# A change to a kernel

A Trainium2 kernel in Tile. Each change is traced through the code before it is run; then its result is given, and at the end why.

## The inputs

From the reference program:

~~~python
D_MODEL = 1024
BATCH = 1
SEQ = 256
DEPTH = 2
CHUNK = 64
N_MIXERS = 2
D_FF = 2816
S5_WIDTH = D_MODEL
S5_GROUP_CH = 16
S5_GROUPS = S5_WIDTH // S5_GROUP_CH
S5_STATE = 64
DT_MIN = 0.001
DT_MAX = 0.1
GMLP_BLOCK = 128
GMLP_WIDTH = D_MODEL
GMLP_HEADS = 8
GMLP_HEAD_CH = GMLP_WIDTH // GMLP_HEADS
DN_ALPHA = (2.0 * DEPTH) ** 0.25
DN_BETA = (8.0 * DEPTH) ** -0.25
LN_EPS = 1e-5
N_S5_LAYERS = (DEPTH + 1) // 2
N_GMLP_LAYERS = DEPTH // 2
kernel_name = "hybrid_s5_gmlp_macaron_deepnorm"
~~~

The reference program's inputs, by name, type and shape:

~~~text
x: float32 [1, 256, 1024]
ln_g: float32 [2, 3, 1024]
ln_b: float32 [2, 3, 1024]
ffn_w_in: float32 [2, 2, 1024, 5632]
ffn_w_out: float32 [2, 2, 2816, 1024]
s5_w_in: float32 [1, 1024, 1024]
s5_a_re: float32 [1, 64, 64]
s5_a_im: float32 [1, 64, 64]
s5_log_dt: float32 [1, 64]
s5_b_re: float32 [1, 64, 64, 16]
s5_b_im: float32 [1, 64, 64, 16]
s5_c_re: float32 [1, 64, 16, 64]
s5_c_im: float32 [1, 64, 16, 64]
s5_d: float32 [1, 1024]
s5_w_glu: float32 [1, 1024, 1024]
s5_b_glu: float32 [1, 1024]
s5_w_out: float32 [1, 1024, 1024]
g_w_in: float32 [1, 1024, 2048]
g_b_in: float32 [1, 2048]
g_ln_g: float32 [1, 1024]
g_ln_b: float32 [1, 1024]
g_w_s: float32 [1, 8, 128, 128]
g_b_s: float32 [1, 8, 128]
g_w_out: float32 [1, 1024, 1024]
~~~

## The kernel

This version passes the check below. Parts that the changes do not touch are left out, as marked.

~~~python
import math
from contextlib import ExitStack
import concourse.bass as bass
import concourse.tile as tile
from concourse import mybir
from concourse.masks import make_identity
from concourse._compat import with_exitstack
F32 = mybir.dt.float32
F32R = mybir.dt.float32r
I32 = mybir.dt.int32
AF = mybir.ActivationFunctionType
ALU = mybir.AluOpType
PSUM = bass.MemoryType.PSUM
P = 128
D = 1024
KD = D // P
SEQ = 256
DFF = 2816
FC = 256
NCH = DFF // FC
ALPHA = math.sqrt(2.0)
EPS = 1e-5
HEADS = 8
PAIRS = 32
CT = 8
T = 4
NS = SEQ // T
TWO_PI = (6.28125, 0.0019350051879882812, 3.019916050561733e-07)
LN2 = (0.693359375, -2.12194440e-4)
ROUND = 1.5 * 2.0 ** 23
SUB = 2048
SUBS = (("ffn", 0, 0), ("s5", 0, 1), ("ffn", 0, 2), ("ffn", 1, 0), ("gmlp", 1, 1), ("ffn", 1, 2))
# ... lines 33 to 39 stand in the diff
        self.specs, self.raws, self.parts = [], {}, {}
# ... lines 41 to 46 stand in the diff
    def load(self):
        i = self.n_loaded
        raw = self.raw_pool.tile([P, SUB], F32, tag="raw", name=f"raw{i}")
        for dst, src in self.specs[i]:
            self.nc.sync.dma_start(out=dst(raw), in_=src)
        self.raws[i] = raw
        self.n_loaded += 1
    def next_block(self):
        i = self.n_split
        if i == self.n_loaded:
            self.load()
        raw = self.raws.pop(i)
        hi = self.split_pool.tile([P, SUB], F32R, tag="hi", name=f"hi{i}")
        lo = self.split_pool.tile([P, SUB], F32R, tag="lo", name=f"lo{i}")
        self.parts[i] = (hi, lo)
        self.n_split += 1
        return raw, hi, lo
    def split(self, pieces=1, eng=None):
        nc = self.nc
        eng = eng or [nc.vector]
        raw, hi, lo = self.next_block()
        w = SUB // pieces
        for p in range(pieces):
            s = slice(p * w, (p + 1) * w)
            nc.scalar.copy(hi[:, s], raw[:, s])
            eng[p % len(eng)].tensor_tensor(lo[:, s], raw[:, s], hi[:, s].bitcast(F32), op=ALU.subtract)
    def split_pieces(self, n):
        nc = self.nc
        raw, hi, lo = self.next_block()
        def piece(p):
            s = slice(p * SUB // n, (p + 1) * SUB // n)
            nc.scalar.copy(hi[:, s], raw[:, s])
            nc.vector.tensor_tensor(lo[:, s], raw[:, s], hi[:, s].bitcast(F32), op=ALU.subtract)
        return piece
    def split_slowly(self):
        nc = self.nc
        raw, hi, lo = self.next_block()
        nc.scalar.copy(hi, raw)
        def rest(p):
            s = slice(p, p + SUB // 2)
# ... lines 87 to 89 left out
        return [lambda p=p: rest(p) for p in (0, SUB // 2)]
    def fill(self):
        end = len(self.specs) if self.limit is None else self.limit
        while self.n_loaded < end and self.n_loaded - self.n_split < N_RAW:
            self.load()
    def tick(self, n=1, pieces=1, eng=None):
# ... lines 96 to 99 left out
        if self.background:
            self.background.pop(0)()
# ... lines 102 to 106 left out
    def done(self, i):
        self.parts.pop(i)
        self.n_done += 1
@with_exitstack
def hybrid(ctx: ExitStack, tc: tile.TileContext, a: dict, out: bass.AP, subs=SUBS):
    nc = tc.nc
    pool = lambda name, bufs, **kw: ctx.enter_context(tc.tile_pool(name=name, bufs=bufs, **kw))
# ... lines 114 to 119 left out
    ln_p = pool("ln", 1)
# ... lines 121 to 132 left out
    ws = Stream(nc, raw_p, split_p)
    def transpose_split(src, hi, lo, n, perm=False):
        ps = mm_p.tile([P, 512], F32, tag="mm", name="tps")
        for j in range(n):
            nc.tensor.transpose(ps[:, j * P:(j + 1) * P], src[:, j * P:(j + 1) * P], ident)
        v = ps[:, :n * P].rearrange("p (n t) -> p n t", n=n)
        if perm:
            v = v.rearrange("p n (k t) -> p n t k", t=T)
            hi, lo = (x.rearrange("p n (t k) -> p n t k", t=T) for x in (hi, lo))
        nc.scalar.copy(hi, v)
# ... lines 143 to 156 left out
    def load_ln(li, si, eng):
        g = ln_p.tile([P, D], F32, tag="gam", name="gam")
        b = ln_p.tile([P, D], F32, tag="bet", name="bet")
# ... lines 160 to 162 left out
    def rstd_of(mv, eps):
        rstd = st_p.tile([P, 2], F32, tag="rstd", name="rstd")
        nc.gpsimd.tensor_scalar(rstd[:, 0:1], mv[:, 1:2], eps, 1.0, op0=ALU.add, op1=ALU.mult)
        nc.gpsimd.tensor_tensor(rstd[:, 1:2], rstd[:, 0:1], mhalf, op=ALU.pow)
        return rstd[:, 1:2]
    def normalize(dst, src, mv, rstd, g, b):
        for n in range(2):
            s = slice(512 * n, 512 * n + 512)
            nc.vector.scalar_tensor_tensor(src[:, s], in0=src[:, s], scalar=mv[:, 0:1], in1=g[:, s], op0=ALU.subtract, op1=ALU.mult)
        for n in range(2):
            s = slice(512 * n, 512 * n + 512)
            nc.vector.scalar_tensor_tensor(dst[:, s], in0=src[:, s], scalar=rstd, in1=b[:, s], op0=ALU.mult, op1=ALU.add)
    def layernorm(t, acc, gb, hscale, eps):
        r = ln_p.tile([P, D], F32, tag="r", name="r", bufs=2)
        st = st_p.tile([P, 2, 6], F32, tag="bst", name="bst")
        for n in range(2):
            s = slice(512 * n, 512 * n + 512)
            nc.vector.scalar_tensor_tensor(r[:, s], in0=h[t][:, s], scalar=hscale, in1=acc[n], op0=ALU.mult, op1=ALU.add)
# ... lines 181 to 184 left out
    def add_cols(w, col, width):
        ids = []
        for kh in range(2):
            src = w[512 * kh:512 * kh + 512, col:col + width].rearrange("(k p) n -> p k n", p=P)
            ids.append(ws.add((lambda raw: raw.rearrange("p (k n) -> p k n", k=4), src)))
        return ids
    def add_rows(w, row):
        src = w[row:row + 256, :].rearrange("(k p) n -> p k n", p=P)
        return ws.add((lambda raw: raw.rearrange("p (k n) -> p k n", k=2), src))
    def in_mm(ids, t, ps, ks):
        for k in ks:
            wh, wl = ws.get(ids[k // 4])
            s = slice(512 * (k % 4), 512 * (k % 4) + 512)
            mm3(ps, xth[t][:, k], xtl[t][:, k], wh[:, s], wl[:, s], k == 0, k == KD - 1)
    def done(ids):
        for i in ids:
            ws.done(i)
    def new_acc():
        return [acc_p.tile([P, 512], F32, tag="acc", name="acc") for _ in range(2)]
    def close(li, si, acc, blocks, mm, gb, hscale, eps, last):
        for t in range(2):
            for j, b in enumerate(blocks):
# ... lines 207 to 210 left out
                if t == 1:
                    ws.done(b)
                    if j == 0:
                        ws.tick(1, 2, [nc.gpsimd, nc.vector])
                elif j < len(blocks) - 1:
                    ws.tick()
            if t == 1 and not last:
                ws.tick(1, 2, [nc.gpsimd, nc.vector])
# ... lines 219 to 223 left out
    def plan_ffn(li, fi, fine):
        w_in, w_out = a["ffn_w_in"][li, fi], a["ffn_w_out"][li, fi]
        ids = {"in": {}, "out": {}}
        def add_in(c):
            ids["in"][c] = []
            for kh in range(2):
                parts = []
                step = 1 if fine and c == 0 else 4
                for k in range(0, 4, step):
                    row = 512 * kh + P * k
                    src = w_in[row:row + P * step, :].rearrange("(k p) (g n) -> p k g n", p=P, g=2)[:, :, :, c * FC:c * FC + FC]
                    dst = lambda raw, k=k, step=step: raw.rearrange("p (k g n) -> p k g n", k=4, g=2)[:, k:k + step]
                    if step == 1:
                        parts.append((lambda raw, dst=dst: dst(raw)[:, 0], src[:, 0]))
                    else:
                        for g in range(2):
                            parts.append((lambda raw, dst=dst, g=g: dst(raw)[:, :, g], src[:, :, g]))
                if step == 1 and kh == 0:
                    parts[2:2] = [(lambda raw: h[1], a["x"][0, P:2 * P, :])]
                ids["in"][c].append(ws.add(*parts))
        add_in(0)
        add_in(1)
        for c in range(2, NCH):
            add_in(c)
            ids["out"][c - 2] = add_rows(w_out, (c - 2) * FC)
        for c in (NCH - 2, NCH - 1):
            ids["out"][c] = add_rows(w_out, c * FC)
        return ids
    def ffn(ids, li, si, first, last):
# ... lines 253 to 259 left out
        def finish_g():
            while pend:
                c, t, g = pend.pop(0)
# ... lines 263 to 265 left out
                for m in range(2):
                    hi, lo = (new_gt(c, m)[:, j, P * t:P * t + P] for j in range(2))
                    nc.scalar.copy(hi, ps[:, m])
# ... lines 269 to 275 left out
        def step_in(c, t):
# ... lines 277 to 280 left out
            ws.tick()
# ... lines 282 to 285 left out
            ws.tick()
        def chunk_in(c):
            for m in range(2):
                ps = mm_p.tile([P, 2, SEQ], F32, tag="mm", name="ips")
                for g in range(2):
                    for k in range(KD):
                        wh, wl = ws.get(ids["in"][c][k // 4])
                        s = slice(512 * (k % 4) + FC * g + P * m, 512 * (k % 4) + FC * g + P * m + P)
                        mm3t(ps[:, g], wh[:, s], wl[:, s], k, k == 0, k == KD - 1)
                    if (m, g) == (1, 1):
                        done(ids["in"][c])
                    if g:
                        act_t(c, m, ps)
                    if (m, g) == (0, 1):
                        finish_g()
                    ws.tick()
        def act_t(c, m, ps):
            sgg = g_p.tile([P, 2, SEQ], F32, tag="sgg", name="sgg")
            sg, g = sgg[:, 0], sgg[:, 1]
            x = new_gt(c, m)
            nc.scalar.activation(sg, ps[:, 0], AF.Silu)
            nc.vector.tensor_tensor(g, ps[:, 1], sg, op=ALU.mult)
            nc.scalar.copy(x[:, 0], g)
            nc.vector.tensor_tensor(x[:, 1], g, x[:, 0].bitcast(F32), op=ALU.subtract)
        def start_in():
            ps = [mm_p.tile([P, 512], F32, tag="mm", name="ips") for _ in range(2)]
            mm = lambda t, k: in_mm(ids["in"][0], t, ps[t], [k])
            make_xt(0, parts=[0])
            split = ws.split_pieces(4)
            split(0)
            make_xt(0, parts=[1])
            mm(0, 0)
            split(1)
            make_xt(1)
            mm(0, 1)
            for k in range(2):
                mm(1, k)
            for k in range(2, 4):
# ... lines 324 to 329 stand in the diff
                for t in range(2):
                    mm(t, 4 + k)
                if k >= 2:
                    ws.tick(0)
            ws.fill()
            ws.tick(2)
            for t in range(2):
                in_act(0, t, ps[t])
            done(ids["in"][0])
        def mm_out(c, t, n, kt, ps):
            gh, gl = (gts[c, kt][:, j, P * t:P * t + P] for j in range(2))
            wh, wl = ws.get(ids["out"][c])
            s = slice(D * kt + 512 * n, D * kt + 512 * n + 512)
            mm3(ps, gh, gl, wh[:, s], wl[:, s], c == 0 and kt == 0, c == NCH - 1 and kt == 1)
        def step_out(c, t):
            if c == 0:
                acc[t] = new_acc()
            for kt in range(2):
                for n in range(2):
                    mm_out(c, t, n, kt, acc[t][n])
            if t == 1:
                ws.done(ids["out"][c])
            ws.tick()
        if first:
            start_in()
            chunk_in(1)
        else:
            step_in(0, 0)
            step_in(1, 0)
            make_xt(1)
            step_in(0, 1)
# ... lines 361 to 367 stand in the diff
                step_out(c - 2, 1)
        c0 = NCH - 3
        close(li, si, acc, [ids["out"][c] for c in range(c0, NCH)], lambda j, t, n, kt, ps: mm_out(c0 + j, t, n, kt, ps),
              gb, 2 * ALPHA, 4 * EPS, last)
    def close_mixer(ids, li, si, operand, gb, hscale, eps, last):
        def mm(j, t, n, kt, ps):
            wh, wl = ws.get(ids[j])
            k = 2 * j + kt
            s = slice(D * kt + 512 * n, D * kt + 512 * n + 512)
            mm3(ps, *operand(k, t), wh[:, s], wl[:, s], k == 0, k == KD - 1)
        acc = [new_acc(), new_acc()]
        for t in range(2):
            for n, kt in [(0, 0), (0, 1), (1, 0), (1, 1)]:
                mm(0, t, n, kt, acc[t][n])
        ws.done(ids[0])
        ws.tick()
        close(li, si, acc, ids[1:], lambda j, *args: mm(j + 1, *args), gb, hscale, eps, last)
    def plan_gmlp():
        cols = [add_cols(a["g_w_in"][0], c, 512) for c in (1024, 1536, 0, 512)]
        return cols, [add_rows(a["g_w_out"][0], 256 * b) for b in range(4)]
    def load_gmlp(pool):
        row = lambda ap: ap.broadcast_to([P, ap.shape[-1]])
        b_v = pool.tile([P, D], F32, name="b_v")
        nc.gpsimd.dma_start(out=b_v, in_=row(a["g_b_in"][0:1, D:2 * D]))
        vg = pool.tile([P, D], F32, name="vg")
        nc.gpsimd.dma_start(out=vg, in_=row(a["g_ln_g"][0:1, :]))
        vb = pool.tile([P, D], F32, name="vb")
        nc.gpsimd.dma_start(out=vb, in_=row(a["g_ln_b"][0:1, :]))
        b_u = load_column(pool, a["g_b_in"][0, 0:D], "b_u")
        b_s = pool.tile([P, HEADS, P], F32, name="b_s")
        nc.gpsimd.dma_start(out=b_s.rearrange("p h i -> p (h i)"), in_=row(a["g_b_s"].rearrange("o h i -> o (h i)")))
        w_s = pool.tile([P, HEADS, P], F32, name="w_s")
        nc.gpsimd.dma_start(out=w_s, in_=a["g_w_s"][0].rearrange("h i j -> i h j"))
        w_st = pool.tile([P, HEADS, P], F32, name="w_st")
        return b_v, vg, vb, b_u, b_s, w_s, w_st
    def prepare_gmlp(par):
        w_s, w_st = par[5:]
        for q in range(2):
# ... lines 406 to 408 left out
            nc.scalar.copy(w_st[:, 4 * q:4 * q + 4], ps.rearrange("p (h i) -> p h i", h=4))
        nc.gpsimd.memset(w_st[64:128, :, 0:64], 0.0)
    def gmlp(plan, par, pool, li, si, first, last):
        cols, rows = plan
        b_v, vg, vb, b_u, b_s, _, w_st = par
        v = [pool.tile([P, D], F32, name=f"v{t}") for t in range(2)]
        u = [pool.tile([P, SEQ], F32, name=f"u{h}") for h in range(HEADS)]
        def step_v(c, t):
            ps = mm_p.tile([P, 512], F32, tag="mm", name="zps")
            in_mm(cols[c], t, ps, range(4))
            ws.tick()
# ... lines 420 to 422 left out
            ws.tick()
            return c, t, ps
        def act_v(c, t, ps):
            z = v[t][:, 512 * c:512 * c + 512]
            nc.vector.tensor_tensor(z, ps, b_v[:, 512 * c:512 * c + 512], op=ALU.add)
            nc.scalar.activation(z, z, AF.Gelu_apprx_tanh)
        def step_u(hd):
            ids = cols[2 + hd // 4]
            ps = mm_p.tile([P, SEQ], F32, tag="mm", name="zps")
            for k in range(KD):
                wh, wl = ws.get(ids[k // 4])
# ... lines 434 to 438 left out
            ws.tick()
# ... lines 440 to 446 left out
        def spatial(hd):
# ... lines 448 to 451 left out
            for j in range(2):
                us = u[hd + j].rearrange("p (t i) -> p t i", t=2)
                x = g_p.tile([P, 2, P], F32, tag="sgg", name="x")
                nc.vector.tensor_tensor(x, ps[:, j], b_s[:, hd + j].unsqueeze(1).broadcast_to([P, 2, P]), op=ALU.add)
                nc.vector.tensor_tensor(us, us, x, op=ALU.mult)
        gated = []
        def split_g(hd):
            x = (gt_p if hd < 7 else g_p).tile([P, 2, SEQ], F32R, tag="gt" if hd < 7 else "sgg", name="gated")
            nc.scalar.copy(x[:, 0], u[hd])
# ... lines 461 to 473 left out
            if hd >= 4:
                spatial(2 * hd - 8)
                for x in range(2):
                    split_g(2 * hd - 8 + x)
        close_mixer(rows, li, si, lambda k, t: [gated[k][:, j, P * t:P * t + P] for j in range(2)], gb, ALPHA, EPS, last)
    def load_column(pool, src, name):
        t = pool.tile([P, CT], F32, name=name)
        with nc.allow_non_contiguous_dma(reason="1024 values, transposed"):
            nc.sync.dma_start(out=t, in_=src.rearrange("(j p) -> p j", p=P))
        return t
    def plan_s5():
        cols = [add_cols(a["s5_w_in"][0], c, 512) for c in (0, 512)]
        glu = [add_rows(a["s5_w_glu"][0], 256 * b) for b in range(4)]
        return cols, glu, [add_rows(a["s5_w_out"][0], 256 * b) for b in range(4)]
    def prepare_s5(sm, qp, dram):
        V, G, A = nc.vector, nc.gpsimd, nc.scalar
        MUL, ADD, SUB, MAX, MIN = ALU.mult, ALU.add, ALU.subtract, ALU.max, ALU.min
        small = lambda name: sm.tile([P, PAIRS], F32, tag="sm", name=name, bufs=8)
        both = lambda name: sm.tile([P, 2, PAIRS], F32, tag="pr", name=name, bufs=2)
        big = lambda name, shape: qp.tile(shape, F32, tag="q", name=name)
        over = lambda x, n: x.unsqueeze(len(x.shape)).broadcast_to([*x.shape, n])
        twice = lambda x: x.unsqueeze(1).broadcast_to([x.shape[0], 2, *x.shape[1:]])
        def tt(o, x, y, op, e=V):
            e.tensor_tensor(o, x, y, op=op)
            return o
        def ts(o, x, s1, op0, s2=None, op1=None, e=V):
            if op1 is None:
                s2, op1 = 1.0, MUL
            e.tensor_scalar(o, x, s1, s2, op0=op0, op1=op1)
            return o
        def stt(o, x, s, op0, y, op1):
            V.scalar_tensor_tensor(o, in0=x, scalar=s, in1=y, op0=op0, op1=op1)
            return o
# ... lines 507 to 513 stand in the diff
            tt(q, x, twice(y[:, 1]), MUL)
            tt(o[:, 0], p[:, 0], q[:, 1], SUB)
            tt(o[:, 1], p[:, 1], q[:, 0], ADD)
        def loads():
            x = val["raw"] = big("s5a", [PAIRS, 4, P])
            for j, nm in enumerate(("s5_a_re", "s5_a_im")):
                G.dma_start(out=x[:, j], in_=a[nm][0].rearrange("(q g) p -> q (g p)", g=2))
            val["dt2"] = sm.tile([PAIRS, 2], F32, name="dt2")
            G.dma_start(out=val["dt2"], in_=a["s5_log_dt"][0].rearrange("(q g) -> q g", g=2))
            for j, nm in enumerate(("s5_d", "s5_b_glu")):
                G.dma_start(out=x[CT * j:CT * j + CT, 3], in_=a[nm][0].rearrange("(j p) -> j p", p=P))
        def turn_a():
            x = val["raw"]
            A.copy(x[:, 2].rearrange("q (g p) -> q g p", g=2), over(val["dt2"], 64))
            ps = mm_p.tile([P, 512], F32, tag="mm", name="aps")
            for j in range(3):
# ... lines 530 to 535 stand in the diff
            val["ldt"] = small("ldt")
            A.copy(val["ldt"], ps[:, 2 * PAIRS:3 * PAIRS])
            dg = sm.tile([P, 2 * CT], F32, name="dg")
            res["d"], res["bg"] = dg[:, 0:CT], dg[:, CT:2 * CT]
            A.copy(res["d"], ps[:, 3 * PAIRS:3 * PAIRS + CT])
            A.mul(res["bg"], ps[:, 3 * PAIRS + CT:3 * PAIRS + 2 * CT], 0.5)
        def exp(x, name):
            v, k, r, e = small("ex"), small("ek"), small("er"), both("ee")
            o = val[name] = small(name)
            ts(v, x, -170.0, MAX, 170.0, MIN)
            ts(k, v, 1.0 / math.log(2.0), MUL, ROUND, ADD)
            ts(k, k, -ROUND, ADD)
            stt(r, k, -LN2[0], MUL, v, ADD)
            stt(r, k, -LN2[1], MUL, r, ADD)
            ts(o, r, 1.0 / 5040.0, MUL)
            for n in (720.0, 120.0, 24.0, 6.0, 2.0, 1.0):
                stt(o, o, 1.0 / n, ADD, r, MUL)
            ts(e[:, 0], k, -126.0, MAX, 127.0, MIN)
            tt(e[:, 1], k, e[:, 0], SUB)
            ts(e, e, 127.0, ADD, ROUND, ADD)
            V.tensor_scalar(e.bitcast(I32), e.bitcast(I32), 23, None, op0=ALU.logical_shift_left)
            stt(o, o, 1.0, ADD, e[:, 0], MUL)
            tt(o, o, e[:, 1], MUL)
        def angle():
            tt(val["ad"], val["aa"], twice(val["dt"]), MUL)
            th, n = val["ad"][:, 1], small("n")
            ts(n, th, 1.0 / (2.0 * math.pi), MUL, ROUND, ADD)
            ts(n, n, -ROUND, ADD)
            for part in TWO_PI:
                stt(th, n, -part, MUL, th, ADD)
            ts(th, th, 3.1415925, MIN, -3.1415925, MAX)
            z = val["zs"][0]
            A.activation(z[:, 0], th, AF.Sin, scale=0.5)
            A.activation(z[:, 1], th, AF.Sin)
        def lambdas():
            aa, z, mag, lam, l1 = val["aa"], val["zs"][0], val["mag"], val["lam"][1], val["l1"]
            tt(z[:, 0], z[:, 0], z[:, 0], MUL)
            ts(z[:, 0], z[:, 0], -2.0, MUL, 1.0, ADD)
            tt(lam, z, twice(mag), MUL)
            tt(m4, mag, mag, MUL)
            tt(m4, m4, m4, MUL)
            sq = both("sq")
            den = val["den"] = small("den")
            tt(sq, aa, aa, MUL)
            tt(den, sq[:, 0], sq[:, 1], ADD)
            V.reciprocal(den, den)
            ts(l1[:, 0], lam[:, 0], -1.0, ADD)
            V.tensor_copy(l1[:, 1], lam[:, 1])
        def coefs():
# ... lines 585 to 591 stand in the diff
            c = cf[T - 1]
            tt(c[:, 0], p[:, 0], q[:, 1], ADD)
            tt(c[:, 1], p[:, 1], q[:, 0], SUB)
            tt(c, c, twice(val["den"]), MUL)
            for t in reversed(range(T - 1)):
# ... lines 597 to 605 stand in the diff
            tt(sq, z, z, MUL, G)
            tt(o[:, 0], sq[:, 0], sq[:, 1], SUB, G)
            tt(o[:, 1], z[:, 0], z[:, 1], MUL, G)
            ts(o[:, 1], o[:, 1], 2.0, MUL, e=G)
            tt(sq, o, o, MUL, G)
            tt(s, sq[:, 0], sq[:, 1], ADD, G)
            ts(s, s, -0.5, MUL, 1.5, ADD, e=G)
            tt(o, o, twice(s), MUL, G)
        def base_table(level):
            if level == 0:
                val["base"] = ln_p.tile([P, 2, PAIRS, 16], F32, tag="gam", name="base")
                G.memset(val["base"][:, 0, :, 0:1], 1.0)
                G.memset(val["base"][:, 1, :, 0:1], 0.0)
            L, z = 1 << level, val["zs"][level + 2]
            zc, zn = (over(z[:, j], L) for j in range(2))
            c, s = (val["base"][:, j, :, 0:L] for j in range(2))
            oc, os = (val["base"][:, j, :, L:2 * L] for j in range(2))
            t = sm.tile([P, 256], F32, tag="fm", name="bt", bufs=2)[:, 0:PAIRS * L].rearrange("p (q k) -> p q k", k=L)
            tt(oc, c, zc, MUL, G)
            tt(t, s, zn, MUL, G)
            tt(oc, oc, t, SUB, G)
            tt(os, c, zn, MUL, G)
            tt(t, s, zc, MUL, G)
            tt(os, os, t, ADD, G)
        def table(r, level):
            q = slice(8 * r, 8 * r + 8)
            if level == 4:
                val["tb"] = big("tb", [P, 2, 8, NS])
                A.copy(val["tb"][:, :, :, 0:16], val["base"][:, :, q])
            L, z, tb = 1 << level, val["zs"][level + 2], val["tb"]
            x = ln_p.tile([P, 2, 2, 8, 32], F32, tag="r", name="tx", bufs=2)[:, :, :, :, 0:L]
            for j in range(2):
                tt(x[:, j], tb[:, :, :, 0:L], twice(over(z[:, j, q], L)), MUL)
            tt(tb[:, 0, :, L:2 * L], x[:, 0, 0], x[:, 1, 1], SUB)
            tt(tb[:, 1, :, L:2 * L], x[:, 0, 1], x[:, 1, 0], ADD)
            if level == 5:
                for i in range(2):
                    G.dma_start(out=res["tc"][2 * r + i, :, 0:512].rearrange("p (j x) -> p j x", j=2),
                                in_=tb[:, :, 4 * i:4 * i + 4].rearrange("p j q k -> p j (q k)"))
        def load_b(j, half):
            nm = ("s5_b_re", "s5_b_im")[j]
            bq = val["bq", j, half] = big(f"bq{j}", [P, 16, 4, 16])
            src = a[nm][0].rearrange("(q g) (b p) c -> g b p q c", g=2, b=2)
            for sq in range(4):
                G.dma_start(out=bq[0:32, :, sq], in_=src[sq // 2, sq % 2][:, 16 * half:16 * half + 16])
        def copy_b(j, half, n):
            bq = val["bq", j, half]
            A.copy(bq[n:2 * n], bq[0:n])
        def clear_rows():
            val["s"] = ln_p.tile([P, 8, 4, 2, 16], F32, tag="bet", name="s")
            G.memset(val["s"], 0.0)
        def b_rows(j, part):
            h = slice(8 * part, 8 * part + 8)
            prod = ln_p.tile([P, 2, 8, 4, 16], F32, tag="r", name="prod", bufs=2)
            for i in range(2):
                bq = val["bq", i, part // 2][:, 8 * (part % 2):8 * (part % 2) + 8]
                tt(prod[:, i], bq, over(val["cq"][:, i ^ j, h], 16), MUL)
            for g in range(2):
                x = slice(2 * g, 2 * g + 2)
                tt(val["s"][:, :, x, g], prod[:, 0, :, x], prod[:, 1, :, x], (SUB, ADD)[j])
        def b_turn(j, part):
            w = big("w", [P, 8, P])
            V.transpose(w.rearrange("p j s -> p (j s)"), val["s"].rearrange("p j s g c -> p (j s g c)"))
            G.dma_start(out=res["rows"][2 * part:2 * part + 2, :, j].rearrange("t p q s -> p t q s"),
                        in_=w.rearrange("p (t q) s -> p t q s", t=2))
        def b_load():
# ... lines 672 to 697 stand in the diff
            src = a[("s5_c_re", "s5_c_im")[j]][0].rearrange("(r e g) c (b p) -> g b e c r p", e=2, g=2, b=2)
            for sq in range(4):
                for e in range(2):
                    r = 32 * sq + 16 * e
                    G.dma_start(out=val["cz"][r:r + 16, j], in_=src[sq // 2, sq % 2, e])
        def c_turn():
            cc = val["cc"] = big("cc", [P, 2, PAIRS, 16])
            V.transpose(cc.rearrange("p j q c -> p (j q c)"), val["cz"].rearrange("p j r c -> p (j r c)"))
            A.mul(cc[:, 1], cc[:, 1], -1.0)
# ... lines 707 to 718 stand in the diff
                G.dma_start(out=res["tc"][:, :, s:s + 128].rearrange("t p x -> p t x"),
                            in_=val["c", d, j].rearrange("p (t q) g c -> p t (q g c)", t=CT))
        def k_products(d):
            if d == 0:
                val["k"] = ln_p.tile([P, CT, 3, 32], F32, tag="bet", name="k")
            n = 2 if d == 0 else 1
            ps = mm_p.tile([P, CT, n, 32], F32, tag="mm", name="kps")
            for ct in range(CT):
                for j in range(2):
                    for q in range(4):
                        c = res["c", j] if d == 0 else val["c", d, j].rearrange("p q g c -> p q (g c)").unsqueeze(1)
# ... lines 730 to 782 stand in the diff
            while work and work[0][0] <= ticks[0] and (credit[0] > 0.0 or work[0][1] == 0):
                _, cost, f = work.pop(0)
                credit[0] -= cost
                f()
            ticks[0] += 1
            if work:
                ws.background.insert(0, tick)
        ws.background.append(tick)
        return res
    def s5(plan, res, qp, li, si, first, last):
        cols, glu, rows = plan
        V, G = nc.vector, nc.gpsimd
        MUL, ADD, SUB = ALU.mult, ALU.add, ALU.subtract
        y = [ln_p.tile([P, 4, SEQ], F32, tag="r", name="y", bufs=2) for _ in range(2)]
        uu = [qp.tile([P, 16, 2, NS // 2], F32, tag="q", name="uu") for _ in range(2)]
        w = [qp.tile([P, 2, 4, P], F32, tag="q", name="w") for _ in range(2)]
        tcs = [qp.tile([P, D], F32, tag="q", name="tc") for _ in range(2)] + [ln_p.tile([P, D], F32, tag="gam", name="tc")]
        fm = [res["sm"].tile([P, 4, NS], F32, tag="fm", name="fm", bufs=2) for _ in range(2)]
        for x in fm:
            G.memset(x[:, :, 0:1], 0.0)
        buf, pend = {}, []
        def buffers():
            buf["yps"] = [mm_p.tile([P, 512], F32, tag="mm", name="yps")[:, 0:SEQ] for _ in range(2)]
        def early_buffers():
            t = [gt_p.tile([P, 2, 4, NS], F32, tag="gt", name="rot") for _ in range(7)]
            buf.update(p=t[0:2], v=t[2], s=t[3], o=t[4:6], h=t[6],
                       pps=[mm_p.tile([P, 2, 4, NS], F32, tag="mm", name="pps") for _ in range(2)])
        def step(c, t, mid=lambda: None):
            ps = acc_p.tile([P, 512], F32, tag="acc", name="ups")
            in_mm(cols[c], t, ps, range(4))
            mid()
            in_mm(cols[c], t, ps, range(4, KD))
            ut = g_p.tile([P, 512], F32, tag="sgg", name="ut")
            nc.scalar.copy(ut, ps)
# ... lines 817 to 820 left out
        def turn_u():
            c, t, ut = pend.pop(0)
# ... lines 823 to 825 left out
            dst = y[c].rearrange("p j (t h k) -> p j t h k", t=T, h=2)[:, :, :, t]
            nc.scalar.copy(dst, ps.rearrange("p j (t k) -> p j t k", t=T))
        def load_w(ct):
            nc.sync.dma_start(out=w[ct % 2], in_=res["rows"][ct])
        def load_tc(ct):
            nc.sync.dma_start(out=tcs[ct % 3], in_=res["tc"][ct])
        def factors(ct):
            m = res["m4"][:, 4 * ct:4 * ct + 4].unsqueeze(2).broadcast_to([P, 4, NS - 1])
            nc.scalar.copy(fm[ct % 2][:, :, 1:NS], m)
# ... lines 835 to 841 left out
        def turned(dst, src, ct):
            tab = tcs[ct % 3][:, 0:512].rearrange("p (j q k) -> p j q k", j=2, q=4)
            for j in range(2):
                V.tensor_tensor(dst[j], src, tab[:, j].unsqueeze(1).broadcast_to([P, 2, 4, NS]), op=MUL)
        def sums(dst, src, ops):
            c, s = src
            for j in range(2):
                x, z = (c[:, 0], s[:, 1]) if j == 0 else (c[:, 1], s[:, 0])
                G.tensor_tensor(dst[:, j], x, z, op=ops[j])
        def scan(ct):
            f = fm[ct % 2].rearrange("p q k -> p (q k)")
            for j in range(2):
                x, z = (buf[n][:, j].rearrange("p q k -> p (q k)") for n in "sv")
                V.tensor_tensor_scan(x, f, z, 0.0, op0=MUL, op1=ADD)
        def read_out(ct):
            x = buf["h"]
            ps = buf["yps"][ct % 2].rearrange("p (t k) -> p t k", t=T)
            u = y[ct // 4][:, ct % 4].rearrange("p (t k) -> p t k", t=T)
            c2 = tcs[ct % 3][:, 512:D].rearrange("p (d j q c) -> p d j q c", d=2, j=2, q=4)
            qs = [slice(32 * q, 32 * q + 32) for q in range(4)]
            for j in range(2):
                for q in range(4):
                    nc.tensor.matmul(ps[qs[q], T - 1], res["c", j][:, 0, 4 * ct + q], x[:, j, q], start=j == 0, stop=j == 1,
                                     tile_position=(0, 32 * q))
            for d in range(T - 1):
                for q in range(4):
                    nc.tensor.matmul(ps[qs[q], d:T - 1], kd[qs[q], ct, d], u[qs[q], 0:T - 1 - d], start=d == 0, stop=False,
                                     tile_position=(32 * q, 32 * q))
            for t in range(T - 1):
                for j in range(2):
                    for q in range(4):
                        c = res["c", j][:, 1, 4 * ct + q] if t == 0 else c2[:, t - 1, j, q]
                        nc.tensor.matmul(ps[qs[q], t, 1:NS], c, x[:, j, q, 0:NS - 1], start=False, stop=t == T - 2 and j == 1,
                                         tile_position=(0, 32 * q))
        def activate(ct):
            yc = y[ct // 4][:, ct % 4]
            V.scalar_tensor_tensor(yc, in0=yc, scalar=res["d"][:, ct:ct + 1], in1=buf["yps"][ct % 2], op0=MUL, op1=ADD)
            nc.scalar.activation(yc, yc, AF.Gelu_apprx_tanh)
            nc.scalar.copy(yx(ct, 0), yc.rearrange("p (t k) -> p t k", t=2))
        def yx(ct, j):
            return xt[:, :, j, ct]
        def split_y(ct):
            yc = y[ct // 4][:, ct % 4]
            G.tensor_tensor(yx(ct, 1), yc.rearrange("p (t k) -> p t k", t=2), yx(ct, 0).bitcast(F32), op=SUB)
        acc = []
        def open_gate():
            for _ in range(4):
# ... lines 889 to 891 left out
        def gate(ct, heads=range(CT)):
            wh, wl = ws.get(glu[ct // 2])
            yh, yl = (yx(ct, j) for j in range(2))
            for n in heads:
# ... lines 896 to 899 left out
                nc.tensor.matmul(o, wl[:, s], yh, start=False, stop=ct == CT - 1 and n % 2 == 1)
            if ct % 2 and n == CT - 1:
                ws.done(glu[ct // 2])
        def half(n):
            return (buf["p"][0], buf["p"][1], buf["v"], buf["s"])[n // 2][:, n % 2].rearrange("p q k -> p (q k)")
        def tanh(n):
            nc.scalar.activation(half(n), acc[n // 2][:, n % 2], AF.Tanh, bias=res["bg"][:, n:n + 1], scale=0.5)
        def finish(n):
            x = half(n)
            z = buf["o"][n % 2][:, 0].rearrange("p q k -> p (q k)")
            V.scalar_tensor_tensor(z.rearrange("p (k t) -> p t k", t=T), in0=x.rearrange("p (t k) -> p t k", t=T), scalar=1.0,
                                   in1=y[n // 4][:, n % 4].rearrange("p (t k) -> p t k", t=T), op0=ADD, op1=MUL)
# ... lines 912 to 914 left out
            else:
                nc.scalar.copy(yx(n, 0), z)
            V.tensor_tensor(yx(n, 1), z, yx(n, 0).bitcast(F32), op=SUB)
        ws.limit = glu[-1] + 1
# ... lines 919 to 928 left out
        def start():
# ... lines 930 to 933 left out
            sums(buf["v"], buf["p"], (ADD, SUB))
# ... lines 935 to 937 left out
            sums(buf["h"], buf["o"], (SUB, ADD))
        step(1, 1, start)
        kd = ln_p.tile([P, CT, 3, 32], F32, tag="bet", name="kd")
        nc.sync.dma_start(out=kd.rearrange("p t d c -> p (t d c)"), in_=res["k"])
        load_tc(2)
        later = []
        slow = lambda: later.extend(ws.split_slowly())
        rest = lambda i: later.pop(0)() if later and i else None
        slow()
        buffers()
        for i in range(CT + 2):
            if i + 1 < CT:
                inject(i + 1)
            if i + 3 < CT:
# ... lines 952 to 955 left out
            if 0 < i < CT:
                turned(buf["p"], buf["pps"][i % 2], i)
            rest(i)
            if i == CT:
                gate(i - 2, range(CT // 2))
            if 0 <= i - 1 < CT:
                read_out(i - 1)
                if i + 2 < CT:
                    load_tc(i + 2)
            if 0 <= i - 2 < CT:
                gate(i - 2, range(CT // 2 if i == CT else 0, CT))
            if 0 < i < CT:
                sums(buf["v"], buf["p"], (ADD, SUB))
            if 0 < i < CT:
                scan(i)
            if i == CT - 1:
                activate(i - 1)
                split_y(i - 1)
            if 0 < i < CT:
                turned(buf["o"], buf["s"], i)
                sums(buf["h"], buf["o"], (SUB, ADD))
            if 0 <= i - 1 < CT and i != CT - 1:
# ... lines 978 to 984 left out
        ws.limit = None
        for n in range(CT):
            tanh(n)
        for n in range(CT):
# ... lines 989 to 992 left out
    with tc.manual_schedule():
        plans = []
        for n, (kind, li, si) in enumerate(subs):
# ... lines 996 to 1001 left out
        kinds = [k for k, _, _ in subs]
# ... lines 1003 to 1007 left out
        ws.fill()
# ... lines 1009 to 1011 left out
        for n, (kind, li, si) in enumerate(subs):
            first, last = n == 0, n == len(subs) - 1
            nxt = kinds[n + 1] if kind == "ffn" and not last else kind
            if nxt != "ffn":
                if stack is None:
                    stack = ExitStack()
                    if nxt == "gmlp":
                        gm = stack.enter_context(tc.tile_pool(name="gm", bufs=1))
                        par = load_gmlp(gm)
                        ws.background += [lambda: None] * 12 + [lambda: prepare_gmlp(par)]
                    else:
                        sm = stack.enter_context(tc.tile_pool(name="sm", bufs=1))
                        qp = stack.enter_context(tc.tile_pool(name="qp", bufs=N_Q))
                        dr = stack.enter_context(tc.tile_pool(name="dr", bufs=1, space=bass.MemoryType.DRAM))
                        res = prepare_s5(sm, qp, dr)
            if kind == "s5" or kind == "gmlp":
                while ws.background:
                    ws.background.pop(0)()
# ... lines 1030 to 1033 left out
            else:
                s5(plans[n], res, qp, li, si, first, last)
# ... lines 1036 to 1038 left out
_INS = ["x", "ln_g", "ln_b", "ffn_w_in", "ffn_w_out", "s5_w_in", "s5_a_re", "s5_a_im", "s5_log_dt", "s5_b_re", "s5_b_im",
# ... lines 1040 to 1056 left out
~~~

## The check

Each version is built for the chip and then run in the instruction-level simulator with its race detector on. The run must end, and the outputs must be finite and agree with the reference within bounds. A version can fail by a data race, a semaphore race, a deadlock, NaN or inf, wrong values, a read of memory that it has not written, or a refusal by the build. The simulator fills memory that was never written with NaN and refuses most reads of bytes that still belong to an earlier tile. Tile gives a tile its slot at its first write; tiles of one tag take their slots in the order in which the code first writes them, while other ready work may be reordered; a deadlock over slots is found when the kernel is built. The race detector takes semaphore waits and drains, with what follows from them, as order. Queue order serves between TensorE's matmuls and transposes, except in the row-tile case below; on another engine it does not order a compute instruction's write after an earlier compute instruction's read, whatever the distance. It also counts as data races, when nothing orders them, two engines on one PSUM bank and 32-partition quadrant, reads included; two matmuls from different row tiles of one tiling mode into one bank and quadrant; and two Pool instructions in which different Q7 cores both read or both write the same 16 partitions, the cores being counted from each operand's start partition. A wait on an engine's compute instruction covers its earlier compute instructions. Most reads of SBUF or PSUM bytes last written under another tensor's name are refused, padding included.

## Change 1, to the kernel above

~~~diff
--- before.py
+++ after.py
@@ -33,7 +33,7 @@
 N_SPLIT = 5
 N_RAW = 3
 N_Q = 6
-PREP_US = 1.3
+PREP_US = 1.4
 class Stream:
     def __init__(self, nc, raw_pool, split_pool):
         self.nc, self.raw_pool, self.split_pool = nc, raw_pool, split_pool
@@ -41,6 +41,7 @@
         self.n_loaded = self.n_split = self.n_done = 0
         self.background = []
         self.limit = None
+        self.early = lambda: None
     def add(self, *parts):
         self.specs.append(parts)
         return len(self.specs) - 1
@@ -324,6 +325,7 @@
                 split(k)
                 for t in range(2):
                     mm(t, k)
+            ws.early()
             split = ws.split_pieces(4)
             for k in range(4):
                 split(k)
@@ -361,7 +363,7 @@
             step_in(1, 1)
         for c in range(2, NCH):
             chunk_in(c)
-            if c == NCH - 2:
+            if c == NCH - 1:
                 gb = load_ln(li, si, nc.gpsimd)
             if c < NCH - 1:
                 step_out(c - 2, 0)
@@ -507,7 +509,7 @@
         m4 = sm.tile([P, PAIRS], F32, name="m4")
         val = {}
         res = {"m4": m4, "sm": sm, "rows": dram.tile([CT, P, 2, 4, P], F32, name="rows"), "tc": dram.tile([CT, P, D], F32, name="tc"),
-               "k": dram.tile([P, CT * 3 * 32], F32, name="kd")}
+               "k": dram.tile([P, CT * 3 * 32], F32, name="kd"), "cf": dram.tile([P, T, 2 * PAIRS], F32, name="cf")}
         def cmul(o, x, y):
             p, q = both("p"), both("q")
             tt(p, x, twice(y[:, 0]), MUL)
@@ -530,6 +532,7 @@
                 nc.tensor.transpose(ps[:, PAIRS * j:PAIRS * j + PAIRS], x[:, j], ident[:PAIRS, :PAIRS])
             nc.tensor.transpose(ps[:, 3 * PAIRS:3 * PAIRS + 2 * CT], x[:2 * CT, 3], ident[:2 * CT, :2 * CT])
             ch = big("ch", [P, 16, 2, PAIRS])
+            val["bf"] = ch[:, 7]
             val.update(aa=ch[:, 0], ad=ch[:, 1], lam=[None, ch[:, 3], ch[:, 4], ch[:, 5]], l1=ch[:, 6],
                        zs=[ch[:, 2]] + [ch[:, 9 + i] for i in range(7)])
             A.copy(val["aa"], ps[:, 0:2 * PAIRS].rearrange("p (j q) -> p j q", j=2))
@@ -585,7 +588,8 @@
             aa, lam, l1 = val["aa"], val["lam"], val["l1"]
             fac = big("fac", [P, 2 * T, 2, PAIRS])
             cf = val["cf"] = [fac[:, t] for t in range(T)]
-            val["cq"] = fac[:, T:2 * T].rearrange("p a b c -> p (a b c)").rearrange("p (r j s) -> p r j s", r=2, s=4)
+            val["cq"] = fac[:, T:2 * T].rearrange("p s r j -> p r j s")
+            val["cqs"], val["cfs"] = fac[:, T:2 * T], fac[:, 0:T]
             p, q = both("p"), both("q")
             tt(p, l1, twice(aa[:, 0]), MUL)
             tt(q, l1, twice(aa[:, 1]), MUL)
@@ -597,9 +601,12 @@
                 cmul(cf[t], cf[t + 1], lam[1])
             for d in (2, 3):
                 cmul(lam[d], lam[d - 1], lam[1])
-        def spread(t):
-            for sq in range(4):
-                A.copy(val["cq"][32 * t:32 * t + 32, :, :, sq], val["cf"][t][32 * sq:32 * sq + 32])
+        def spread():
+            G.dma_start(out=res["cf"], in_=val["cfs"].rearrange("p t r j -> p t (r j)"))
+            for t in range(T):
+                G.dma_start(out=val["cqs"][32 * t:32 * t + 32].rearrange("p s r j -> p s (r j)"),
+                            in_=res["cf"][:, t].rearrange("(s p) x -> p s x", p=32))
+            A.copy(val["bf"], val["cf"][T - 1])
         def seed(i):
             z, o = val["zs"][i], val["zs"][i + 1]
             sq, s = (sm.tile([P, *n, PAIRS], F32, tag=f"z{len(n)}", name="zq", bufs=1) for n in ((2,), ()))
@@ -672,26 +679,30 @@
             b = val["b"] = big("b", [P, 2, PAIRS, 16])
             for j, nm in enumerate(("s5_b_re", "s5_b_im")):
                 G.dma_start(out=b[:, j], in_=a[nm][0].rearrange("(q g) p c -> (g p) q c", g=2))
-        def pads():
-            val["bar"] = [ln_p.tile([P, PAIRS, 2, 16], F32, tag="r", name=f"bar{j}", bufs=2) for j in range(2)]
-            for j in range(2):
+        def pads(j):
+            if j < 2:
                 x = qp.tile([P, 2, PAIRS, 2, 16], F32, tag="c", name=f"cm{j}", bufs=2)
                 val["c", 0, j], val["c", 1, j] = x[:, 0], x[:, 1]
                 res["c", j] = x.rearrange("p d q g c -> p d q (g c)")
                 G.memset(x, 0.0)
-                G.memset(val["bar"][j], 0.0)
+            else:
+                val["bar"] = [ln_p.tile([P, PAIRS, 2, 16], F32, tag="r", name=f"bar{j}", bufs=2) for j in range(2)]
+                for x in val["bar"]:
+                    G.memset(x, 0.0)
         def pad(dst, src):
             for g in range(2):
                 s = slice(64 * g, 64 * g + 64)
                 A.copy(dst[s, :, g], src[s])
         def product(j, x, y, dst, signs):
-            pq = big("pq", [P, 2, PAIRS, 16])
+            if "pq" not in val:
+                val["pq"] = ln_p.tile([P, 2, PAIRS, 16], F32, tag="gam", name="pq")
+            pq = val["pq"]
             tt(pq[:, 0], x[:, j], over(y[:, 0], 16), MUL)
             tt(pq[:, 1], x[:, 1 - j], over(y[:, 1], 16), MUL)
             tt(pq[:, 0], pq[:, 0], pq[:, 1], signs[j])
             pad(dst, pq[:, 0])
         def b_bar(j):
-            product(j, val["b"], val["cf"][T - 1], val["bar"][j], (SUB, ADD))
+            product(j, val["b"], val["bf"], val["bar"][j], (SUB, ADD))
         def c_load(j):
             if j == 0:
                 val["cz"] = big("cz", [P, 2, 16, 32])
@@ -707,12 +718,9 @@
             for j in range(2):
                 pad(val["c", 0, j], cc[:, j])
         def c_lam(d, j):
-            if d > 1 and j == 0:
-                if d == 2:
-                    val["cl"] = [big("cl", [P, PAIRS, 2, 16]) for _ in range(2)]
-                    for x in val["cl"]:
-                        G.memset(x, 0.0)
-                val["c", d, 0], val["c", d, 1] = val["cl"]
+            if d > 1:
+                val["c", d, j] = big("cl", [P, PAIRS, 2, 16])
+                G.memset(val["c", d, j], 0.0)
             product(j, val["cc"], val["lam"][d], val["c", d, j], (ADD, SUB))
             if d > 1:
                 s = 512 + 256 * (d - 2) + 128 * j
@@ -730,53 +738,57 @@
                         nc.tensor.matmul(ps[32 * q:32 * q + 32, ct], val["bar"][j][:, 4 * ct + q].rearrange("p g c -> p (g c)"),
                                          c[:, :, 4 * ct + q], start=j == 0, stop=j == 1, tile_position=(0, 32 * q))
             A.copy(val["k"][:, :, d:d + n], ps)
-            if d:
+            if d == 2:
                 G.dma_start(out=res["k"], in_=val["k"].rearrange("p t d c -> p (t d c)"))
         work = []
         def add(first, cost, f, *args):
             work.append((first, cost, lambda: f(*args)))
-        add(0, 0, loads)
-        add(1, 0, c_load, 0)
-        add(2, 0, c_load, 1)
-        add(2, 0, pads)
-        add(3, 0, b_load)
-        add(4, 0.1, turn_a)
-        add(5, 2.4, lambda: exp(val["ldt"], "dt"))
-        add(6, 1.0, angle)
-        add(7, 2.4, lambda: exp(val["ad"][:, 0], "mag"))
-        add(8, 1.3, c_turn)
-        add(9, 1.3, lambdas)
-        add(10, 0, seed, 0)
-        add(10, 3.0, coefs)
-        for t in range(T):
-            add(11, 0, spread, t)
-        for i, (f, *args) in enumerate([(b_bar, 0), (b_bar, 1), (c_lam, 1, 0), (c_lam, 1, 1), (k_products, 0), (c_lam, 2, 0),
-                                        (c_lam, 2, 1), (k_products, 2), (c_lam, 3, 0), (c_lam, 3, 1)]):
-            add(12, 0 if f is k_products else 1.8, f, *args)
-            if i < 6:
-                add(12, 0, seed, i + 1)
-        for level in range(4):
-            add(20 + level, 0, base_table, level)
-        add(24, 0, clear_rows)
+        loads()
+        ws.early = turn_a
+        add(1, 2.4, lambda: exp(val["ldt"], "dt"))
+        add(2, 1.0, angle)
+        add(3, 2.4, lambda: exp(val["ad"][:, 0], "mag"))
         for j in range(2):
-            add(24, 0, load_b, j, 0)
-        for r in range(4):
-            for level in (4, 5):
-                add(25, (1.1, 1.9)[level - 4], table, r, level)
-            if r < 2:
-                for n in (32, 64):
-                    add(28, 0, copy_b, r, 0, n)
+            add(2, 0, load_b, j, 0)
+        add(4, 1.3, lambdas)
+        add(4, 0, seed, 0)
+        add(5, 3.0, coefs)
+        add(5, 0, spread)
+        add(6, 0, clear_rows)
+        for i in range(1, 4):
+            add(6, 0, seed, i)
+        for r in range(2):
+            for n in (32, 64):
+                add(6, 0, copy_b, r, 0, n)
+        late = [(seed, 4), (base_table, 0), (seed, 5), (base_table, 1), (seed, 6), (base_table, 2), (base_table, 3), (pads, 0), (pads, 1)]
         for part in range(4):
             for j in range(2):
-                add(30, 1.9, b_rows, j, part)
-                add(30, 1.3, b_turn, j, part)
+                add(10, 1.9, b_rows, j, part)
+                add(10, 1.3, b_turn, j, part)
+                if late:
+                    add(10, 0, *late.pop(0))
             if part == 0:
                 for j in range(2):
-                    add(30, 0, load_b, j, 1)
+                    add(10, 0, load_b, j, 1)
             if part == 1:
                 for j in range(2):
                     for n in (32, 64):
-                        add(30, 0, copy_b, j, 1, n)
+                        add(10, 0, copy_b, j, 1, n)
+        for x in late:
+            add(10, 0, *x)
+        for r in range(4):
+            for level in (4, 5):
+                add(20, (1.1, 1.9)[level - 4], table, r, level)
+            if r == 1:
+                add(20, 0, c_load, 0)
+                add(20, 0, c_load, 1)
+        add(20, 0, pads, 2)
+        add(20, 0, b_load)
+        add(30, 1.3, c_turn)
+        for f, *args in [(c_lam, 1, 0), (b_bar, 0), (b_bar, 1), (c_lam, 1, 1)] + [(c_lam, d, j) for d in (2, 3) for j in range(2)]:
+            add(30, 2.1, f, *args)
+        add(50, 0, k_products, 0)
+        add(51, 0, k_products, 2)
         credit, ticks = [0.0], [0]
         def tick():
             credit[0] = min(credit[0] + PREP_US, 1.5 * PREP_US)
~~~

### Trace

1. Hunks in order.
 - `PREP_US` goes from 1.3 to 1.4: the credit per tick.
 - `Stream.early` is added, a no-op by default.
 - `start_in` calls `ws.early()` between its two weight halves.
 - `load_ln` moves from chunk `NCH - 2` to `NCH - 1` (tags "gam" and "bet", one slot each).
 - `res` gains the DRAM tile `cf`, [128, 4, 64].
 - `val["bf"]` names `ch[:, 7]`.
 - `cq` becomes a permuted view of the upper half of `fac`; `cqs` and `cfs` name the two halves.
 - `spread` becomes one DMA to DRAM, four DMAs back, and a copy into `bf`.
 - `pads` is split in three; `pq` moves from tag "q" to "gam"; `b_bar` reads `bf`; for d > 1 `c_lam` takes a fresh "q" tile `cl` per (d, j); `k` goes to DRAM only when d is 2.
 - The work list is reordered: `loads` runs at once, `turn_a` through `ws.early`, rows come before tables, and the c work and k products come last.

2. `ws.early = turn_a`. Does it run with its inputs issued? `prepare_s5` calls `loads()` directly, and the main loop reaches `prepare_s5` before the FFN body for an "ffn" whose next sub-block is "s5". `start_in` belongs to the first FFN, so `ws.early()` is then `turn_a`. It writes an "mm" PSUM tile while the two `ips` tiles are open. The slot count of `mm_p` is on a left-out line, so that is not settled here. Nothing printed shows a fault.

3. `spread`, indices. `cfs` is `fac[:, 0:4]`, [128, 4, 2, 32], viewed as [128, 4, 64], which is the shape of `res["cf"]`. For t = 0, `res["cf"][:, 0].rearrange("(s p) x -> p s x", p=32)` is [32, 4, 64]; the target `cqs[0:32]` is [32, 4, 64]. Partition 32s + p lands at row p, slot s, which matches the removed copy `cq[32t:32t+32, :, :, sq] = cf[t][32sq:32sq+32]`. For t = 3 the target is rows 96 to 127. The SBUF operand takes its partitions from dim 0, and only the DRAM side is regrouped, as the Trainium skill's DMA page asks. The view `"p s r j -> p r j s"` gives `cq[:, r, j, s]` the same meaning as before. The DRAM write-then-read is on a Tile tile, so the dependency is tracked. This closes.

4. `bf`. Plane 7 of `ch` was unnamed: the planes used are 0 to 6 and 9 to 15, with 8 unused too. `A.copy(val["bf"], val["cf"][T - 1])` copies [128, 2, 32] into [128, 2, 32] before `b_bar` reads it. Legal. Its effect is to free `b_bar` from `fac`, but it gives `ch` one more late reader.

5. Tag "q", six slots (`N_Q = 6`). In the new order the first writes are: `s5a`, `ch`, `bq0`, `bq1` (half 0), `fac`, then a `w` for each `b_turn`, with `bq0`, `bq1` of half 1 written after part 0; then `tb`, `cz`, `b`, `cc`, `cl`. Which of these are alive together?
 - `s5a`: its printed last reads are the transposes in `turn_a`. It is free early.
 - `ch`: holds `zs`, `lam` and `bf`. `table` reads `val["zs"][level + 2]`, `c_lam` reads `val["lam"][d]`, `b_bar` reads `bf`. In the new list all of these come after every `b_rows` and `b_turn`. It is alive throughout the rows.
 - `fac`: `b_rows` reads `val["cq"]` up to part 3. Alive throughout the rows.
 - `bq0`, `bq1` of half 0: `b_rows` reads `val["bq", i, part // 2]`, so parts 0 and 1 use half 0. Both i are read for each j, so both tiles live until `b_rows(1, 1)`.
 - `bq0`, `bq1` of half 1: first written by `load_b(j, 1)`, last read in part 3.

6. The rows by hand.
 - Before part 0: `ch`, `fac`, `bq0`, `bq1` hold four slots; two are free.
 - `b_turn(0, 0)`: first `w`, fifth slot. `b_turn(1, 0)`: second `w`, sixth slot.
 - `if part == 0`: `load_b(0, 1)` takes a slot once the first `w` has been stored to `res["rows"]`; `load_b(1, 1)` takes the one of the second `w`. Both stores are earlier work, so these waits end. Held now: `ch`, `fac`, two tiles of half 0, two of half 1. That is six of six.
 - Part 1, j = 0: `b_rows(0, 1)` needs only "r" tiles and `val["s"]`, and runs.
 - `b_turn(0, 1)`: `w = big("w", [P, 8, P])`, first written by `V.transpose(...)`. This is a seventh "q" tile.

7. Can any of the six slots be released without that transpose?
 - Half 0 of `bq` needs `b_rows(1, 1)`. That is `tt` with the default engine V, after the transpose in code order under `tc.manual_schedule()`. It also writes `val["s"]`, which the pending transpose must read first, so a write-after-read dependency holds it as well, whatever the scheduler does.
 - Half 1 of `bq` needs `b_rows` of parts 2 and 3, behind further `w` tiles.
 - `fac` needs the same parts.
 - `ch` needs the tables and `c_lam`, which follow. `tb` and `cl` are themselves "q" tiles first written after this `w`.
 So no release comes before the transpose, and the transpose cannot have its slot. It is a cycle.

8. Is the count consistent with the version that passes? There the list runs `b_bar`, `c_lam` and `k_products` and then all eight `table` calls before the first `b_rows`. So `lam` and `zs`, and with them `ch`, are finished when the rows begin, and `tb` is finished too. The peak in part 1 is then `fac`, four `bq` and one `w`: six. The bound is met exactly, and the new order adds `ch` as the seventh. The two counts agree with `N_Q = 6`.

9. Could the load of half 1 be placed after part 1 at run time? The additions sit in one list popped from the front; `load_b(j, 1)` stands between part 0 and part 1. The `late` items interleaved (seeds, base tables, `pads`) take tags "z1", "z0", "fm", "gam" and "c", not "q". Slots of one tag are granted in the order of the code's first writes, so `w` cannot overtake the loads. Pacing by `PREP_US` shifts when items are popped, not their order. The cycle stands on every schedule.

10. The rest, briefly. "gam": `base` is last read by the level-4 `table` of r = 3, before `pq` is first written; that order closes. `pq` against the later `load_ln` depends on the tick on which the work falls. `k` to DRAM: `k_products(0)` writes d = 0 and 1, `k_products(2)` writes d = 2, then the store follows; all three planes are written. `cl` is cleared by `G.memset` before `pad` fills it. None of these is met before the slot cycle.

11. Weighing. The index and dataflow changes hold where the lines are printed. The reorder extends the life of `ch` over the row building, so part 1 needs seven "q" tiles from six slots. This is certain, and is found when the kernel is built. The forecast is a deadlock over the "q" slots at `b_turn(0, 1)`.

Verdict before the run: it deadlocks (chance of passing: 4 in 100).

### Result

The version deadlocked.

~~~text
DeadlockException: Deadlock detected!
Tile raw15_935 (needed by I-936, InstDMACopy from kernel.py::52) is waiting for a slot of tag 'raw' of pool 'raw' (bufs=3); all of that tag's slots are held by raw12_713, raw13_751, raw14_777.
Tile w_888 (needed by I-889, InstStreamTranspose from kernel.py::675) is waiting for a slot of tag 'q' of pool 'qp' (bufs=6); all of that tag's slots are held by bq0_359, bq0_818, bq1_364, bq1_823, ch_205, fac_475.
If the tiles on a line above must be live at the same time, raise bufs= for their tag or give some of them another tag.
  line 1065, in kernel: with tile.TileContext(nc) as tc:
~~~

## Trying a fix

Steps 6 and 7 found it: `w_888` is the transpose output of `b_turn(0, 1)`, and the holders are `ch_205`, `fac_475`, `bq0_359`, `bq1_364`, `bq0_818`, `bq1_823`. The half-1 loads must follow part 1, which adds no slot; the `raw15_935` wait is likely downstream.

~~~diff
--- before.py
+++ after.py
@@ -768,8 +768,7 @@
                 if late:
                     add(10, 0, *late.pop(0))
-            if part == 0:
+            if part == 1:
                 for j in range(2):
                     add(10, 0, load_b, j, 1)
-            if part == 1:
                 for j in range(2):
                     for n in (32, 64):
~~~

Parts 0 and 1 then need `ch`, `fac`, two half-0 tiles and two `w`: six. The half-1 loads wait only for earlier stores or rows, and parts 2 and 3 again need six. At `c_lam(3, 1)` the count is at most six. What remains is the pacing of `base`, `pq` and `k` against `load_ln` on "gam" and "bet": by the printed ticks the work ends near tick 51, before it. Left-out lines keep some doubt. Chance of passing: 79 in 100.

The patched version passed the check.

The run confirms the cause and the moved loads: all the slot waits close, and the pacing against `load_ln` met no fault. The patch cures the fault, on a version not run on a chip. It gives up the overlap of the half-1 loads with part 1 and keeps the rest of the change. Calling the `raw15_935` wait downstream was an inference, as lines of `Stream.tick` are left out; the patch does not touch the stream, and the wait is gone. The word "must" in the try is too strict: by the count, which was not run, one of the two loads could stay after part 0, since `ch`, `fac`, three `bq` tiles and one `w` make six.

## Why change 1 failed

The rule, from the message and the stated slot order, is that a tile waits for a slot of its tag until a holder's last use is done; a holder whose last use depends on the waiting instruction, or is kept behind it by the order on its engine, cannot help. The counts come from the code. Before the change the tables and `c_lam` ran ahead of the rows, so `ch` was finished when they began.

On a chip. The build stops while the instructions are being ordered, so no program exists and nothing reaches a chip.

The trace in hindsight. The forecast was right, and steps 5 and 6 decided it. One argument in step 7 is false: the `tt` calls of `b_rows(1, 1)` that read `bq` write `prod`, a tile of tag "r" with two slots, and only the later ones write `val["s"]`. The write-after-read on `val["s"]` therefore does not hold the release of half 0; the code order on the Vector engine does. Step 9's claim that the cycle stands on every schedule goes too far for the same reason. Step 8's recount of the earlier kernel holds.

Step 2 left the slots of `mm_p` open, and step 10 left `pq` against `load_ln` open. The failing build does not settle `pq` against `load_ln`. The patched version keeps both `ws.early = turn_a` and `pq` in tag "gam", and the check found no fault there. The trace did not foresee the wait on tag "raw".

To carry over. When a work list is reordered, recount every tile of a shared slot tag at the point of each new first write, including tiles whose last uses were moved later. Compare the count with `bufs`; where it is higher, check whether some holder can be released without the waiting instruction, by its dependencies and by the order on its engine.
